# A change to a kernel

A Trainium2 kernel in Tile. Each change is traced through the code before it is run; then its result is given, and at the end why.

## The inputs

From the reference program:

~~~python
D_MODEL = 1024
BATCH = 1
SEQ = 1024
DEPTH = 1
D_MIX = 2 * D_MODEL
D_POOL = D_MIX // 2
D_MLSTM = D_MIX - D_POOL
POOL_WINDOWS = (2, 4, 8, 16)
N_POOL_GROUPS = len(POOL_WINDOWS)
POOL_GROUP_DIM = D_POOL // N_POOL_GROUPS
N_HEADS = 4
HEAD_DIM = D_MLSTM // N_HEADS
QKV_BLOCK = 4
N_QKV_BLOCKS = D_MLSTM // QKV_BLOCK
CONV_WIDTH = 5
CHUNK = 128
N_DIRS = 2
EPS = 1e-6
NEG_INF = -1e30
D_MIX_2 = D_MODEL
HEAD_DIM_2 = 64
W_A = D_MIX_2 // 4
W_B = D_MIX_2 // 4
W_C = D_MIX_2 - W_A - W_B
N_HEADS_A = W_A // HEAD_DIM_2
N_Q_HEADS = W_C // HEAD_DIM_2
GQA_GROUP = 4
N_KV_HEADS = N_Q_HEADS // GQA_GROUP
KV_W = N_KV_HEADS * HEAD_DIM_2
CONV_WIDTH_2 = 31
CONV_PAD = CONV_WIDTH_2 // 2
WINDOW = 128
BLOCK = 128
N_BUCKETS = 32
MAX_DISTANCE = 128
LN_EPS = 1e-5
NEG_INF_2 = -1e30
DEEPNORM_ALPHA = (2 * DEPTH) ** 0.25
DEEPNORM_BETA = (8 * DEPTH) ** -0.25
SPLITS = (W_A, W_A, W_A,
          W_B, W_B, W_B,
          W_C, KV_W, KV_W, W_C)
_drawn_inputs = setup_inputs
def setup_inputs(seed=0):
    out = dict(first_inputs(seed))
    for name, value in second_inputs(seed + 1).items():
        if name != "x":
            out[name + "_2"] = value
    return out
def setup_inputs(seed=0):
    import zlib
    import numpy as np
    out = dict(_drawn_inputs(seed))
    spreads = {}
    factors = {'conv_b': 3.953,
     'ln_in_b_2': 2.77,
     'gmlp_ln_g_2': 8.0,
     'gmlp_ln_b_2': 53.043,
     'b_spatial_2': 6.273,
     'conv_b_2': 8.0,
     'conv_ln_g_2': 8.0,
     'conv_ln_b_2': 39.963,
     'attn_sink_2': 64.0,
     'rel_bias_2': 5.475,
     'post_ln_b_2': 2.737}
    for name, (base, spread) in spreads.items():
        noise = np.random.default_rng([zlib.crc32(name.encode()), seed]).standard_normal(out[name].shape)
        drawn = base * np.exp(spread * noise) if base else spread * noise
        out[name] = __import__('jax').numpy.asarray(drawn.astype(out[name].dtype))
    for name, factor in factors.items():
        out[name] = (out[name] * factor).astype(out[name].dtype)
    return out
~~~

## The kernel

This version passes the check below. Parts that the changes do not touch are left out, as marked.

~~~python
import math
from contextlib import ExitStack
import numpy as np
import concourse.bass as bass
import concourse.tile as tile
from concourse import mybir
F32 = mybir.dt.float32
F32R = mybir.dt.float32r
BF16 = mybir.dt.bfloat16
AF = mybir.ActivationFunctionType
ALU = mybir.AluOpType
DRAM = bass.MemoryType.DRAM
PSUM = bass.MemoryType.PSUM
P = 128
S = 1024
NJ = S // P
D = 1024
KD = D // P
NH = 4
HD = 256
WINDOWS = (2, 4, 8, 16)
NB = 64 // 2
EPS = 1e-6
LN_EPS = 1e-5
BIG = 1e30
ALPHA = 2.0 ** 0.25
GELU_C = math.sqrt(2.0 / math.pi)
V_GIN, V_PSC, V_CB, V_MHW, V_SKIP, V_CW = 0, 8, 16, 24, 32, 40
V_CW2, V_CB2, V_CLG, V_CLB, V_BS, V_EDGE = 80, 142, 144, 146, 148, 152
NV = 212
class Net:
# ... lines 32 to 37 left out
    def pool(self, stack, name, side="left", bufs=1):
        return stack.enter_context(
            self.tc.tile_pool(name=name, bufs=bufs, side=side, reuse_waits="tile")
        )
    def t(self, pool, shape, tag, dt=F32, bufs=None):
        return pool.tile(shape, dt, tag=tag, name=self.name(tag), bufs=bufs)
    def bank(self, tag="b"):
        return self.ps.tile([P, 512], F32, tag=tag, name=self.name(tag))
    def load(self, dst, src):
        self.nc.sync.dma_start(dst, src)
    def split(self, src, hi, lo, lo_eng):
        self.nc.scalar.activation(hi, src, AF.Copy)
        lo_eng.tensor_tensor(lo, src, hi.bitcast(F32), ALU.subtract)
    def mm(self, *args, **kw):
        self.nc.tensor.matmul(*args, **kw)
    def tr(self, out, in_, n=P):
        self.nc.tensor.transpose(out, in_, self.ident[:n, :n])
    def weight(self, src, lo_eng=None):
        raw = self.t(self.ws, [P, KD, P], "raw")
        self.load(raw[:], src)
        hi = self.t(self.ws, [P, KD, P], "whi", F32R)
        lo = self.t(self.ws, [P, KD, P], "wlo", F32R)
        self.split(raw[:], hi[:], lo[:], lo_eng or self.nc.gpsimd)
        return hi, lo
# ... lines 62 to 78 stand in the diff
            out, in_, self.mhalf[:, 0:1].to_broadcast([P, n]), ALU.pow
        )
    def setup(self, stack):
# ... lines 82 to 91 left out
        self.vec = self.t(c, [P, NV], "vec")
# ... lines 93 to 95 left out
        self.hvec = self.t(c, [P, V_BS], "hvec")
        nc.vector.tensor_scalar(self.hvec[:], self.vec[:, 0:V_BS], 0.5, None, ALU.mult)
        d = self.dram
# ... lines 99 to 104 stand in the diff
        self.d_sk = d.tile([KD, P, S], F32, name="d_sk")
        self.d_m = d.tile([2, NJ, NH, P], F32, name="d_m")
        self.d_w = d.tile([2, NJ, NH, P], F32, name="d_w")
        self.d_dc = d.tile([2, NH, NJ], F32, name="d_dc")
        self.d_bias = d.tile([8, P, 512], F32, name="d_bias")
    def bias_rows(self):
        with ExitStack() as st:
            p = self.pool(st, "biasp")
            oh = self.t(p, [33, 512], "oh")
            self.load(oh[:], self.a["onehot"])
            rb = self.t(p, [33, 8], "rb")
            self.nc.vector.memset(rb[32:33, :], -BIG)
            self.load(rb[0:32, :], self.a["rel_bias"])
            b = self.bank()
            self.mm(b[0:8, :], rb[:], oh[:], start=True, stop=True)
            sb = self.t(p, [8, 512], "sb")
            self.nc.vector.tensor_copy(sb[:], b[0:8, :])
            self.load(self.d_bias[:], sb[:, None, :].to_broadcast([8, P, 512]))
# ... lines 123 to 152 left out
    def zgate(self, banks, out):
        nc = self.nc
        for h in range(2):
            sl = slice(h * 512, h * 512 + 512)
            nc.scalar.activation(out[:, sl], banks[h][:], AF.Tanh, scale=0.5)
            nc.vector.scalar_tensor_tensor(
                out[:, sl], out[:, sl], 1.0, banks[h][:], ALU.add, ALU.mult
            )
    def pool_branch(self, uhi, ulo, yhi, ylo):
        nc, a = self.nc, self.a
# ... lines 163 to 176 stand in the diff
                        nc.scalar.activation(
                            u[:, PADL + h * 512 : PADL + h * 512 + 512], banks[h][:], AF.Copy
# ... lines 179 to 185 stand in the diff
                        )
                        cur, step = nxt, step * 2
# ... lines 188 to 214 left out
                for i in range(2):
                    m = 2 * g + i
                    for h in range(2):
# ... lines 218 to 226 left out
                        nc.vector.scalar_tensor_tensor(
                            zz[i][:, sl], b[:], self.hvec[:, V_PSC + m : V_PSC + m + 1], zz[i][:, sl], ALU.mult, ALU.mult
                        )
                    self.split(zz[i][:], yhi[:, m, :], ylo[:, m, :], nc.vector)
# ... lines 231 to 240 stand in the diff
                    self.split(
                        raw[:], hi[:, :, q * P : (q + 1) * P], lo[:, :, q * P : (q + 1) * P], nc.gpsimd
# ... lines 243 to 259 left out
    def mx_branch(self, uhi, ulo, cT, sts, gacc):
        nc, a = self.nc, self.a
        with ExitStack() as st:
# ... lines 263 to 266 left out
            for i in range(KD):
# ... lines 268 to 327 left out
                if i % 2 == 1:
                    h = i // 2
                    for j0 in range(0, NJ, 4):
# ... lines 331 to 339 left out
                                    stop=k == 1,
                                )
# ... lines 342 to 352 stand in the diff
                wz = self.t(p, [P, S], "wz", bufs=2)
                nc.gpsimd.tensor_scalar(
                    wz[:], z[:], self.hvec[:, V_MHW + i : V_MHW + i + 1], 0.0, ALU.mult, ALU.add
                )
                self.load(self.d_wz[i], wz[:])
                nc.vector.scalar_tensor_tensor(
                    z[:], cT[:, i, :], self.hvec[:, V_SKIP + i : V_SKIP + i + 1], z[:], ALU.mult, ALU.mult
                )
                self.load(self.d_sk[i], z[:])
# ... lines 362 to 453 left out
    def ln_head_out(self, p, hs, j):
        nc = self.nc
        st6 = self.t(p, [P, NH, 6], "st6", bufs=2)
        mv = self.t(p, [P, NH, 2], "mv", bufs=2)
        for h in range(NH):
            nc.vector.bn_stats(st6[:, h, :], hs[:, j, h * HD : (h + 1) * HD])
            nc.vector.bn_aggr(mv[:, h, :], st6[:, h, :])
        rs = self.t(p, [P, NH], "rs", bufs=2)
# ... lines 462 to 476 stand in the diff
        self.load(wz[:], self.d_wz[:, :, tk].rearrange("k p t -> p k t"))
        sk = self.t(p, [P, KD, P], "skl", bufs=2)
        self.load(sk[:], self.d_sk[:, :, tk].rearrange("k p t -> p k t"))
        for q in range(2):
# ... lines 481 to 486 left out
            nc.vector.tensor_tensor(wq, b[:], wq, ALU.mult)
            nc.gpsimd.tensor_tensor(o, wq, sq, ALU.add)
# ... lines 489 to 499 stand in the diff
                    j = step if d == 0 else NJ - 1 - step
                    tk = slice(j * P, (j + 1) * P)
                    rcol = [d * 32 + h for h in range(NH)]
# ... lines 503 to 531 left out
                    if step < NJ - 1:
                        cn = self.t(p, [P, D], "cl", bufs=3)
# ... lines 534 to 541 stand in the diff
                        o = b[:, 0 : HD + 1]
                        self.mm(o, pt[:, h, :], vt[:, h, :], start=True, stop=step == 0)
# ... lines 544 to 556 left out
                        rd = self.t(p, [P, 1], "rd", bufs=8)
# ... lines 558 to 564 stand in the diff
                            for k in range(2):
                                sb = self.bank()
# ... lines 567 to 570 left out
                                else:
                                    x = (d * NH + h) * NJ + j
                                    nc.vector.scalar_tensor_tensor(
# ... lines 574 to 576 left out
                                        sb[:, 0 : HD + 1],
                                        ALU.mult,
# ... lines 579 to 585 stand in the diff
        st6 = self.t(p, [P, 2, 6], "ls6", bufs=2)
        mv = self.t(p, [P, 2], "lmv", bufs=2)
        for q in range(2):
            nc.vector.bn_stats(st6[:, q, :], x[:, q * 512 : (q + 1) * 512])
        nc.vector.bn_aggr(mv[:], st6[:].rearrange("p a b -> p (a b)"))
        ve = self.t(p, [P, 1], "lve", bufs=2)
        rs = self.t(p, [P, 1], "lrs", bufs=2)
        nc.vector.tensor_scalar(ve[:], mv[:, 1:2], eps, None, ALU.add)
        self.rsqrt(rs[:], ve[:], 1)
        nc.vector.tensor_scalar(x, x, mv[:, 0:1], rs[:], ALU.subtract, ALU.mult)
    def bcast_row(self, pool, r, tag):
        t = self.t(pool, [P, D], tag)
        self.load(t[:], self.a["rows"][r : r + 1, :].to_broadcast([P, D]))
        return t
    def out_m(self, hs, x2hi, x2lo):
        nc, a = self.nc, self.a
# ... lines 602 to 643 stand in the diff
                for q in range(2):
                    b = self.bank()
# ... lines 646 to 648 left out
                    nc.scalar.activation(x2hi[:, 4 * q : 4 * q + 4, tk], b3, AF.Copy)
# ... lines 650 to 796 stand in the diff
                b = self.bank()
# ... lines 798 to 812 left out
            for q in range(2):
                sl = slice(q * 512, q * 512 + 512)
                for i in range(2):
                    b = self.bank()
# ... lines 817 to 823 stand in the diff
                    )
# ... lines 825 to 831 stand in the diff
        with ExitStack() as st:
            p = self.pool(st, "spa")
            wsT = self.t(p, [P, 4, P], "wsT")
            self.load(wsT[:], a["w_sT"])
            lg = self.t(p, [P, HD], "lg")
# ... lines 837 to 843 stand in the diff
                for q in range(2):
                    raw = self.t(self.ws, [P, KD, P], "raw")
                    self.load(raw[:], a["w_in_2"][16 + 2 * c + q])
                    sl = slice(q * P, (q + 1) * P)
                    self.split(raw[:], hi[:, :, sl], lo[:, :, sl], nc.gpsimd)
                for j in range(NJ):
# ... lines 850 to 866 stand in the diff
                    nc.scalar.activation(t1[:], t1[:], AF.Tanh, scale=GELU_C)
                    nc.vector.scalar_tensor_tensor(o, t1[:], 1.0, z, ALU.add, ALU.mult)
                    if c == 1:
                        st6 = self.t(p, [P, 6], "as6", bufs=2)
                        mv = self.t(p, [P, 2], "amv", bufs=2)
# ... lines 872 to 876 left out
                        self.rsqrt(rs[:], ve[:], 1)
                        nc.vector.tensor_scalar(rs[:], rs[:], 0.5, None, ALU.mult)
# ... lines 879 to 891 stand in the diff
                self.mm(b[:], wsT[:, h, :], gv[:, :, es], start=True, stop=True)
                t = self.t(p, [P, NJ, 64], "st", bufs=2)
# ... lines 894 to 942 stand in the diff
        )
        self.ws = pools
# ... lines 945 to 951 stand in the diff
            ust = ExitStack()
            up = self.pool(ust, "up", side="right")
            uhi = self.t(up, [P, KD, S], "uhi", F32R)
            ulo = self.t(up, [P, KD, S], "ulo", F32R)
# ... lines 956 to 961 stand in the diff
                self.pool_branch(uhi, ulo, yhi, ylo)
# ... lines 963 to 966 left out
            with ExitStack() as st:
                self.wstream(st)
# ... lines 969 to 976 stand in the diff
            hs = self.t(hp, [P, NJ, D], "big")
            xst = ExitStack()
# ... lines 979 to 981 left out
            xp = self.pool(xst, "xp", side="right")
            x2hi = self.t(xp, [P, KD, S], "x2hi", F32R)
# ... lines 984 to 996 stand in the diff
    def arr(n):
# ... lines 998 to 1006 left out
    w2 = mt(arr("w_in_2")[0])
    order = list(range(12, 16)) + [16, 17] + list(range(18, 22)) + list(range(6, 12)) + list(range(0, 6))
# ... lines 1009 to 1028 left out
        right = w - 1 - left
# ... lines 1030 to 1032 left out
    cw = arr("conv_w")[0].reshape(5, KD, P).transpose(2, 1, 0).reshape(P, 40)
# ... lines 1034 to 1074 left out
~~~

## The check

Each version is built for the chip and then run in the instruction-level simulator with its race detector on. The run must end, and the outputs must be finite and agree with the reference within bounds. A version can fail by a data race, a semaphore race, a deadlock, NaN or inf, wrong values, a read of memory that it has not written, or a refusal by the build. The simulator fills memory that was never written with NaN and refuses most reads of bytes that still belong to an earlier tile. Tile gives a tile its slot at its first write; tiles of one tag take their slots in the order in which the code first writes them, while other ready work may be reordered; a deadlock over slots is found when the kernel is built.

## Change 1, to the kernel above

~~~diff
--- before.py
+++ after.py
@@ -62,17 +62,13 @@
     def proj_t(self, src, xhi, xlo, lo_eng=None):
         whi, wlo = self.weight(src, lo_eng)
         banks = [self.bank("pj"), self.bank("pj")]
-        for w, xs in ((whi, (xhi, xlo)), (wlo, (xhi,))):
-            for k in range(KD):
-                for x in xs:
-                    for h in range(2):
-                        self.mm(
-                            banks[h][:],
-                            w[:, k, :],
-                            x[:, k, h * 512 : (h + 1) * 512],
-                            start=(w is whi and x is xhi and k == 0),
-                            stop=(w is wlo and k == KD - 1),
-                        )
+        for h in range(2):
+            sl = slice(h * 512, (h + 1) * 512)
+            n = 0
+            for w, x in ((whi, xhi), (whi, xlo), (wlo, xhi)):
+                for k in range(KD):
+                    self.mm(banks[h][:], w[:, k, :], x[:, k, sl], start=n == 0, stop=n == 3 * KD - 1)
+                    n += 1
         return banks
     def rsqrt(self, out, in_, n):
         self.nc.gpsimd.tensor_tensor(
@@ -99,6 +95,7 @@
         self.d_h = d.tile([S, D], F32, name="d_h")
         self.d_x2 = d.tile([S, D], F32, name="d_x2")
         self.d_q = d.tile([KD, P, S], F32, name="d_q")
+        self.d_qq = d.tile([4, P, S], F32, name="d_qq")
         self.d_v = d.tile([NJ, P, D], F32, name="d_v")
         self.d_c = d.tile([NJ, P, D], F32, name="d_c")
         self.d_wz = d.tile([KD, P, S], F32, name="d_wz")
@@ -163,14 +160,15 @@
         PADL = 8
         with ExitStack() as st:
             p = self.pool(st, "poolb")
-            for g, w in enumerate(WINDOWS):
+            pu = self.pool(st, "poolu")
+            for g, w in reversed(list(enumerate(WINDOWS))):
                 left = (w - 1) // 2
                 right = w - 1 - left
                 phi = self.t(p, [P, 2, S], "phi", F32R, bufs=1)
                 plo = self.t(p, [P, 2, S], "plo", F32R, bufs=1)
                 for i in range(2):
                     banks = self.proj_t(a["w_in"][2 * g + i], uhi, ulo)
-                    u = self.t(p, [P, S + 16], "u", bufs=2)
+                    u = self.t(pu, [P, S + 16], "u", bufs=2)
                     nc.gpsimd.memset(u[:, 0:PADL], 0.0)
                     nc.gpsimd.memset(u[:, PADL + S :], 0.0)
                     for h in range(2):
@@ -179,7 +177,7 @@
                         )
                     cur, n, step = u, S + 16, 1
                     while step < w:
-                        nxt = self.t(p, [P, S + 16], "s", bufs=2)
+                        nxt = self.t(pu, [P, S + 16], "s", bufs=2)
                         n -= step
                         nc.vector.tensor_tensor(
                             nxt[:, 0:n], cur[:, 0:n], cur[:, step : step + n], ALU.add
@@ -231,10 +229,11 @@
     def out_pool(self, yhi, ylo):
         nc, a = self.nc, self.a
         with ExitStack() as st:
-            p = self.pool(st, "outp", side="right")
+            ab = [self.pool(st, f"outp{q}", side="right") for q in range(2)]
+            p = self.pool(st, "outx", side="right")
             for c in range(4):
-                hi = self.t(p, [P, KD, 256], "ohi", F32R, bufs=2)
-                lo = self.t(p, [P, KD, 256], "olo", F32R, bufs=2)
+                hi = self.t(ab[c % 2], [P, KD, 256], f"ohi{c % 2}", F32R)
+                lo = self.t(ab[c % 2], [P, KD, 256], f"olo{c % 2}", F32R)
                 for q in range(2):
                     raw = self.t(self.ws, [P, KD, P], "raw")
                     self.load(raw[:], a["w_out"][0, 2 * c + q])
@@ -342,11 +341,13 @@
                         nc.scalar.activation(
                             sts[:, j0 : j0 + 4, h, :], b[:].rearrange("p (j t) -> p j t", t=P), AF.Copy
                         )
-    def mz_branch(self, uhi, ulo, cT):
+    def mz_branch(self, uhi, ulo, cT, gacc, gsm):
         nc, a = self.nc, self.a
         with ExitStack() as st:
             p = self.pool(st, "mzp")
             for i in range(KD):
+                if i == 2:
+                    self.gates(gacc, gsm)
                 banks = self.proj_t(a["w_in"][24 + i], uhi, ulo)
                 z = self.t(p, [P, S], "mz", bufs=2)
                 self.zgate(banks, z)
@@ -462,15 +463,13 @@
         ve = self.t(p, [P, NH], "ve", bufs=2)
         nc.vector.tensor_scalar(ve[:], mv[:, :, 1], EPS, None, ALU.add)
         self.rsqrt(rs[:], ve[:], NH)
+        nb = self.t(p, [P, NH], "nb", bufs=2)
+        nc.vector.scalar_tensor_tensor(nb[:], mv[:, :, 0], -1.0, rs[:], ALU.mult, ALU.mult)
         hn = self.t(p, [P, D], "hn", bufs=2)
         for h in range(NH):
-            nc.vector.tensor_scalar(
-                hn[:, h * HD : (h + 1) * HD],
-                hs[:, j, h * HD : (h + 1) * HD],
-                mv[:, h, 0:1],
-                rs[:, h : h + 1],
-                ALU.subtract,
-                ALU.mult,
+            sl = slice(h * HD, (h + 1) * HD)
+            nc.scalar.activation(
+                hn[:, sl], hs[:, j, sl], AF.Identity, bias=nb[:, h : h + 1], scale=rs[:, h : h + 1]
             )
         tk = slice(j * P, (j + 1) * P)
         wz = self.t(p, [P, KD, P], "wzl", bufs=2)
@@ -489,11 +488,12 @@
     def mlstm(self, hs, sts):
         nc = self.nc
         with ExitStack() as st:
+            pb = self.pool(st, "mlsb", side="right")
             p = self.pool(st, "mls", side="right")
             C = {}
             for d in range(2):
                 for h in range(NH):
-                    C[d, h] = self.t(p, [P, 2, HD + 1], f"C{d}{h}")
+                    C[d, h] = self.t(pb, [P, 2, HD + 1], f"C{d}{h}")
             done = set()
             for step in range(NJ):
                 for d in range(2):
@@ -534,8 +534,8 @@
                         self.load(cn[:], self.d_c[j])
                         for h in range(NH):
                             sl = slice(h * HD, (h + 1) * HD)
-                            nc.vector.tensor_scalar(
-                                cn[:, sl], cn[:, sl], self.wsN[:, j, rcol[h] : rcol[h] + 1], None, ALU.mult
+                            nc.scalar.activation(
+                                cn[:, sl], cn[:, sl], AF.Copy, scale=self.wsN[:, j, rcol[h] : rcol[h] + 1]
                             )
                     for h in range(NH):
                         b = self.bank("pj")
@@ -558,7 +558,7 @@
                         nc.vector.reciprocal(rd[:], den[:])
                         hsl = hs[:, j, h * HD : (h + 1) * HD]
                         if j not in done:
-                            nc.vector.tensor_scalar(hsl, b[:, 0:HD], rd[:], None, ALU.mult)
+                            nc.scalar.activation(hsl, b[:, 0:HD], AF.Copy, scale=rd[:])
                         else:
                             nc.vector.scalar_tensor_tensor(hsl, b[:, 0:HD], rd[:], hsl, ALU.mult, ALU.add)
                         if step < NJ - 1:
@@ -579,7 +579,7 @@
                                         ALU.add,
                                     )
                     if j in done:
-                        self.ln_head_out(p, hs, j)
+                        self.ln_head_out(pb, hs, j)
                     done.add(j)
     def ln_full(self, p, x, eps):
         nc = self.nc
@@ -602,42 +602,46 @@
         with ExitStack() as st:
             p = self.pool(st, "wm")
             go, g2, b2 = (self.bcast_row(p, r, f"row{r}") for r in range(3))
-            his, los = [], []
-            for c in range(2):
-                hi = self.t(p, [P, KD, 512], f"mhi{c}", F32R)
-                lo = self.t(p, [P, KD, 512], f"mlo{c}", F32R)
+            hp = self.pool(st, "wmh")
+            pw = self.pool(st, "wmw")
+            w4 = self.pool(st, "wm4")
+            def weights(c):
+                hi = self.t(pw, [P, KD, 512], f"mhi{c}", F32R)
+                lo = self.t(pw, [P, KD, 512], f"mlo{c}", F32R)
                 for q in range(4):
-                    raw = self.t(p, [P, KD, P], "raw", bufs=2)
+                    raw = self.t(w4, [P, KD, P], "w4", bufs=5)
                     self.load(raw[:], a["w_out"][1, 4 * c + q])
                     sl = slice(q * P, (q + 1) * P)
                     self.split(raw[:], hi[:, :, sl], lo[:, :, sl], nc.gpsimd if q % 2 else nc.vector)
-                his.append(hi)
-                los.append(lo)
-            for j in (4, 3, 5, 2, 6, 1, 7, 0):
-                tk = slice(j * P, (j + 1) * P)
-                yh = self.t(p, [P, KD, P], "yh", F32R, bufs=1)
-                yl = self.t(p, [P, KD, P], "yl", F32R, bufs=1)
+                return hi, lo
+            def start(j):
+                yh = self.t(w4, [P, KD, P], "w4", F32R, bufs=5)
+                yl = self.t(w4, [P, KD, P], "w4", F32R, bufs=5)
                 y = hs[:, j, :].rearrange("p (k t) -> p k t", t=P)
                 self.split(y, yh[:], yl[:], nc.vector)
-                h = self.t(p, [P, D], "h", bufs=2)
-                self.load(h[:], self.d_h[tk, :])
-                for c in range(2):
-                    b = self.bank("pj")
-                    n = 0
+                h = self.t(hp, [P, D], "h", bufs=2)
+                self.load(h[:], self.d_h[j * P : (j + 1) * P, :])
+                return yh, yl, h
+            def half(c, yh, yl, h):
+                b = self.bank("pj")
+                n = 0
+                hi, lo = ws[c]
+                for yy, w in ((yh, hi), (yh, lo), (yl, hi)):
                     for k in range(KD):
-                        for yy, w in ((yh, his[c]), (yh, los[c]), (yl, his[c])):
-                            self.mm(b[:], yy[:, k, :], w[:, k, :], start=n == 0, stop=n == 3 * KD - 1)
-                            n += 1
-                    sl = slice(c * 512, c * 512 + 512)
-                    nc.vector.tensor_tensor(h[:, sl], h[:, sl], b[:], ALU.add)
-                junk = self.t(p, [P, D], "junk", BF16, bufs=1)
-                ss = self.t(p, [P, 1], "ss", bufs=2)
+                        self.mm(b[:], yy[:, k, :], w[:, k, :], start=n == 0, stop=n == 3 * KD - 1)
+                        n += 1
+                sl = slice(c * 512, c * 512 + 512)
+                nc.vector.tensor_tensor(h[:, sl], h[:, sl], b[:], ALU.add)
+            def finish(j, h):
+                tk = slice(j * P, (j + 1) * P)
+                junk = self.t(hp, [P, D], "junk", BF16, bufs=1)
+                ss = self.t(hp, [P, 1], "ss", bufs=2)
                 nc.scalar.activation(junk[:], h[:], AF.Square, accum_out=ss[:])
                 nc.vector.tensor_scalar(ss[:], ss[:], 1.0 / D, EPS, ALU.mult, ALU.add)
-                r = self.t(p, [P, 1], "r", bufs=2)
+                r = self.t(hp, [P, 1], "r", bufs=2)
                 self.rsqrt(r[:], ss[:], 1)
                 nc.vector.scalar_tensor_tensor(h[:], h[:], r[:], go[:], ALU.mult, ALU.mult)
-                self.ln_full(p, h[:], LN_EPS)
+                self.ln_full(hp, h[:], LN_EPS)
                 nc.gpsimd.tensor_tensor(h[:], h[:], g2[:], ALU.mult)
                 nc.gpsimd.tensor_tensor(h[:], h[:], b2[:], ALU.add)
                 self.load(self.d_x2[tk, :], h[:])
@@ -650,147 +654,64 @@
                     nc.vector.tensor_tensor(
                         x2lo[:, 4 * q : 4 * q + 4, tk], b3, x2hi[:, 4 * q : 4 * q + 4, tk].bitcast(F32), ALU.subtract
                     )
-    def attention(self, xhi, xlo, y2):
+            ws = [weights(0)]
+            order = (4, 3, 5, 2, 1, 0, 6, 7)
+            first = [start(j) for j in order[:2]]
+            for y in first:
+                half(0, *y)
+            ws.append(weights(1))
+            for j, y in zip(order, first):
+                half(1, *y)
+                finish(j, y[2])
+            for j in order[2:]:
+                y = start(j)
+                half(0, *y)
+                half(1, *y)
+                finish(j, y[2])
+    def background(self, gen):
+        self.bg = gen
+    def tick(self, n=None):
+        while self.bg is not None and (n is None or n > 0):
+            try:
+                next(self.bg)
+            except StopIteration:
+                self.bg = None
+            if n is not None:
+                n -= 1
+    def conf_front(self, p, xhi, xlo, acc):
         nc, a = self.nc, self.a
-        with ExitStack() as st:
-            p = self.pool(st, "att")
-            bias = self.t(p, [P, 8, 384], "bias")
-            d = self.d_bias[:]
-            self.load(
-                bias[:], bass.AP(tensor=d.tensor, offset=d.offset + 127, ap=[[511, P], [P * 512, 8], [1, 384]])
-            )
-            sink = self.t(p, [P, 8], "sink")
-            self.load(sink[:], a["sink"][None, :].to_broadcast([P, 8]))
-            kT = self.t(p, [P, 2, S], "kT")
-            banks = self.proj_t(a["w_in_2"][4], xhi, xlo)
+        yps = []
+        for i in range(2):
+            tb = self.t(p, [P, S], "tb", bufs=1)
+            banks = self.proj_t(a["w_in_2"][12 + i], xhi, xlo)
             for h in range(2):
-                sl = slice(h * 512, h * 512 + 512)
-                for kv in range(2):
-                    src = banks[h][kv * 64 : kv * 64 + 64, :]
-                    nc.scalar.activation(kT[0:64, kv, sl], src, AF.Copy)
-                    nc.vector.tensor_copy(kT[64:128, kv, sl], src)
-            vT = self.t(p, [P, S], "vT")
-            vn = self.t(p, [P, NJ, P], "vn")
-            banks = self.proj_t(a["w_in_2"][5], xhi, xlo)
+                nc.scalar.activation(tb[:, h * 512 : h * 512 + 512], banks[h][:], AF.Tanh, scale=0.5)
+            yp = self.t(p, [P, S + 30], f"yp{i}", bufs=1)
+            nc.gpsimd.memset(yp[:, 0:15], 0.0)
+            nc.gpsimd.memset(yp[:, S + 15 :], 0.0)
+            banks = self.proj_t(a["w_in_2"][10 + i], xhi, xlo)
             for h in range(2):
-                nc.scalar.activation(vT[:, h * 512 : h * 512 + 512], banks[h][:], AF.Copy)
-            for q in range(2):
-                b = self.bank()
-                for n in range(4):
-                    self.tr(b[:, n * P : (n + 1) * P], vT[:, (4 * q + n) * P : (4 * q + n + 1) * P])
-                nc.scalar.activation(vn[:, 4 * q : 4 * q + 4, :], b[:].rearrange("p (n c) -> p n c", c=P), AF.Copy)
-            qT = self.t(p, [P, 4, S], "qT")
-            sg = self.t(p, [P, 4, S], "sg")
-            for i in range(4):
-                banks = self.proj_t(a["w_in_2"][i], xhi, xlo)
-                for h in range(2):
-                    nc.scalar.activation(qT[:, i, h * 512 : h * 512 + 512], banks[h][:], AF.Copy, scale=0.125)
-            for i in range(4):
-                banks = self.proj_t(a["w_in_2"][6 + i], xhi, xlo)
-                self.zgate(banks, sg[:, i, :])
-            for n in range(NJ):
-                tq = slice(n * P, (n + 1) * P)
-                k0 = max(n - 1, 0) * P
-                k1 = min(n + 2, NJ) * P
-                nk = k1 - k0
-                bo = k0 - (n - 1) * P
-                mx = self.t(p, [P, 8], "mx", bufs=2)
-                sm = self.t(p, [P, 8], "sm", bufs=2)
-                nm = self.t(p, [P, 8], "nm", bufs=2)
-                sc = []
-                for h in range(8):
-                    b = self.bank("pj")
-                    pr = slice((h % 2) * 64, (h % 2) * 64 + 64)
-                    self.mm(b[:, 0:nk], qT[pr, h // 2, tq], kT[pr, h // 4, k0:k1], start=True, stop=True)
-                    s = self.t(p, [P, 384], "s", bufs=9)
-                    nc.vector.tensor_tensor_reduce(
-                        out=s[:, 0:nk],
-                        in0=b[:, 0:nk],
-                        in1=bias[:, h, bo : bo + nk],
-                        scale=1.0,
-                        scalar=-BIG,
-                        op0=ALU.add,
-                        op1=ALU.max,
-                        accum_out=mx[:, h : h + 1],
-                    )
-                    sc.append(s)
-                nc.vector.tensor_tensor(mx[:], mx[:], sink[:], ALU.max)
-                nc.vector.tensor_scalar(nm[:], mx[:], -1.0, None, ALU.mult)
-                es = self.t(p, [P, 8], "es", bufs=2)
-                nc.vector.tensor_tensor(es[:], sink[:], mx[:], ALU.subtract)
-                nc.scalar.activation(es[:], es[:], AF.Exp)
-                ob = self.bank()
-                for h in range(8):
-                    s = sc[h]
-                    nc.scalar.activation(
-                        s[:, 0:nk], s[:, 0:nk], AF.Exp, bias=nm[:, h : h + 1], accum_out=sm[:, h : h + 1]
-                    )
-                    b = self.bank()
-                    nb = nk // P
-                    for q in range(nb):
-                        self.tr(b[:, q * P : (q + 1) * P], s[:, q * P : (q + 1) * P])
-                    pT = self.t(p, [P, 384], "pT", bufs=3)
-                    if h % 2:
-                        nc.scalar.activation(pT[:, 0:nk], b[:, 0:nk], AF.Copy)
-                    else:
-                        nc.vector.tensor_copy(pT[:, 0:nk], b[:, 0:nk])
-                    kv = h // 4
-                    for q in range(nb):
-                        self.mm(
-                            ob[:, h * 64 : h * 64 + 64],
-                            pT[:, q * P : (q + 1) * P],
-                            vn[:, k0 // P + q, kv * 64 : kv * 64 + 64],
-                            start=q == 0,
-                            stop=q == nb - 1,
-                        )
-                nc.vector.tensor_tensor(sm[:], sm[:], es[:], ALU.add)
-                rd = self.t(p, [P, 8], "rd", bufs=2)
-                nc.vector.reciprocal(rd[:], sm[:])
-                nc.vector.tensor_scalar(rd[:], rd[:], 0.5, None, ALU.mult)
-                on = self.t(p, [P, 8, 64], "on", bufs=2)
-                nc.vector.tensor_tensor(
-                    on[:],
-                    ob[:].rearrange("p (h e) -> p h e", e=64),
-                    rd[:, :, None].to_broadcast([P, 8, 64]),
-                    ALU.mult,
+                nc.vector.scalar_tensor_tensor(
+                    yp[:, 15 + h * 512 : 527 + h * 512], tb[:, h * 512 : h * 512 + 512], 1.0, banks[h][:], ALU.add, ALU.mult
                 )
-                o2 = on[:].rearrange("p h e -> p (h e)")
-                b = self.bank()
-                for i in range(4):
-                    self.tr(b[:, i * P : (i + 1) * P], o2[:, i * P : (i + 1) * P])
-                nc.vector.tensor_tensor(
-                    y2[:, 4:8, tq], b[:].rearrange("p (i t) -> p i t", t=P), sg[:, :, tq], ALU.mult
-                )
-    def conformer(self, xhi, xlo, y2):
-        nc, a = self.nc, self.a
-        with ExitStack() as st:
-            p = self.pool(st, "conf")
-            acc = self.t(p, [P, 2, S], "acc")
-            bgt = self.t(p, [P, 2, S], "bgt")
+            yps.append(yp)
+        def conv():
             for i in range(2):
-                tb = self.t(p, [P, S], "tb", bufs=1)
-                banks = self.proj_t(a["w_in_2"][12 + i], xhi, xlo)
-                for h in range(2):
-                    nc.scalar.activation(tb[:, h * 512 : h * 512 + 512], banks[h][:], AF.Tanh, scale=0.5)
-                yp = self.t(p, [P, S + 30], "yp", bufs=1)
-                nc.gpsimd.memset(yp[:, 0:15], 0.0)
-                nc.gpsimd.memset(yp[:, S + 15 :], 0.0)
-                banks = self.proj_t(a["w_in_2"][10 + i], xhi, xlo)
-                for h in range(2):
-                    nc.vector.scalar_tensor_tensor(
-                        yp[:, 15 + h * 512 : 527 + h * 512], tb[:, h * 512 : h * 512 + 512], 1.0, banks[h][:], ALU.add, ALU.mult
-                    )
                 cw = V_CW2 + 31 * i
                 nc.vector.tensor_scalar(
-                    acc[:, i, :], yp[:, 0:S], self.hvec[:, cw : cw + 1], self.vec[:, V_CB2 + i : V_CB2 + i + 1], ALU.mult, ALU.add
+                    acc[:, i, :], yps[i][:, 0:S], self.hvec[:, cw : cw + 1], self.vec[:, V_CB2 + i : V_CB2 + i + 1], ALU.mult, ALU.add
                 )
+                yield
                 for k in range(1, 31):
                     nc.vector.scalar_tensor_tensor(
-                        acc[:, i, :], yp[:, k : k + S], self.hvec[:, cw + k : cw + k + 1], acc[:, i, :], ALU.mult, ALU.add
-                    )
-            for i in range(2):
-                banks = self.proj_t(a["w_in_2"][14 + i], xhi, xlo)
-                self.zgate(banks, bgt[:, i, :])
+                        acc[:, i, :], yps[i][:, k : k + S], self.hvec[:, cw + k : cw + k + 1], acc[:, i, :], ALU.mult, ALU.add
+                    )
+                    yield
+        self.background(conv())
+    def conf_back(self, acc, y2):
+        nc = self.nc
+        with ExitStack() as st:
+            p = self.pool(st, "conf")
             mv = self.t(p, [P, NJ, 2], "cmv")
             yn = self.t(p, [P, NJ, HD], "yn")
             for j in range(NJ):
@@ -817,7 +738,7 @@
                     for j in range(4):
                         self.tr(b[:, j * P : (j + 1) * P], yn[:, 4 * q + j, i * P : (i + 1) * P])
                     z = self.t(p, [P, 512], "cz", bufs=2)
-                    th = self.t(p, [P, 512], "cth", bufs=2)
+                    th = self.t(p, [P, 512], "cth", bufs=1)
                     gl, bl = V_CLG + i, V_CLB + i
                     nc.scalar.activation(
                         z[:], b[:], AF.Identity, scale=hg[:, gl : gl + 1], bias=hg[:, bl : bl + 1]
@@ -825,7 +746,7 @@
                     nc.scalar.activation(th[:], z[:], AF.Tanh)
                     nc.vector.scalar_tensor_tensor(z[:], th[:], 1.0, z[:], ALU.add, ALU.mult)
                     nc.vector.scalar_tensor_tensor(
-                        y2[:, 2 + i, sl], z[:], 0.5, bgt[:, i, sl], ALU.mult, ALU.mult
+                        y2[:, 2 + i, sl], z[:], 0.5, y2[:, 2 + i, sl], ALU.mult, ALU.mult
                     )
     def spatial(self, xhi, xlo, y2):
         nc, a = self.nc, self.a
@@ -837,7 +758,8 @@
             lb = self.t(p, [P, HD], "lb")
             self.load(lg[:], a["rows"][5:6, 0:HD].to_broadcast([P, HD]))
             self.load(lb[:], a["rows"][5:6, HD : 2 * HD].to_broadcast([P, HD]))
-            bufs = [self.t(p, [P, NJ, HD], f"ga{c}") for c in range(3)]
+            gu = self.t(p, [P, NJ, HD], "gu")
+            gv = self.t(p, [P, NJ, HD], "gv")
             for c in (1, 0, 2):
                 hi = self.t(p, [P, KD, HD], "ahi", F32R, bufs=1)
                 lo = self.t(p, [P, KD, HD], "alo", F32R, bufs=1)
@@ -850,17 +772,19 @@
                     tk = slice(j * P, (j + 1) * P)
                     b = self.bank("pj")
                     n = 0
-                    for k in range(KD):
-                        for x, w in ((xhi, hi), (xhi, lo), (xlo, hi)):
+                    for x, w in ((xhi, hi), (xhi, lo), (xlo, hi)):
+                        for k in range(KD):
                             self.mm(b[:, 0:HD], x[:, k, tk], w[:, k, :], start=n == 0, stop=n == 3 * KD - 1)
                             n += 1
-                    o = bufs[c][:, j, :]
                     z = b[:, 0:HD]
+                    t1 = self.t(p, [P, HD], "g1", bufs=3)
                     if c == 2:
-                        nc.scalar.activation(o, z, AF.Tanh, scale=0.5)
-                        nc.vector.scalar_tensor_tensor(o, o, 1.0, z, ALU.add, ALU.mult)
+                        nc.scalar.activation(t1[:], z, AF.Tanh, scale=0.5)
+                        nc.vector.scalar_tensor_tensor(t1[:], t1[:], 1.0, z, ALU.add, ALU.mult)
+                        nc.gpsimd.tensor_tensor(gu[:, j, :], gu[:, j, :], t1[:], ALU.mult)
+                        self.tick(1)
                         continue
-                    t1 = self.t(p, [P, HD], "g1", bufs=2)
+                    o = (gu, gv)[c][:, j, :]
                     nc.scalar.activation(t1[:], z, AF.Square)
                     nc.vector.tensor_scalar(t1[:], t1[:], 0.044715, 1.0, ALU.mult, ALU.add)
                     nc.vector.tensor_tensor(t1[:], t1[:], z, ALU.mult)
@@ -879,13 +803,7 @@
                         nc.vector.tensor_scalar(o, o, mv[:, 0:1], rs[:], ALU.subtract, ALU.mult)
                         nc.gpsimd.tensor_tensor(o, o, lg[:], ALU.mult)
                         nc.gpsimd.tensor_tensor(o, o, lb[:], ALU.add)
-            gu, gv, gg = bufs
-            nc.gpsimd.tensor_tensor(
-                gg[:].rearrange("p j c -> p (j c)"),
-                gg[:].rearrange("p j c -> p (j c)"),
-                gu[:].rearrange("p j c -> p (j c)"),
-                ALU.mult,
-            )
+                    self.tick(1)
             for h in range(4):
                 b = self.bank()
                 es = slice(h * 64, h * 64 + 64)
@@ -894,49 +812,176 @@
                 nc.vector.tensor_scalar(
                     t[:].rearrange("p j e -> p (j e)"), b[:], self.vec[:, V_BS + h : V_BS + h + 1], 0.25, ALU.add, ALU.mult
                 )
-                nc.vector.tensor_tensor(gg[:, :, es], t[:], gg[:, :, es], ALU.mult)
+                nc.vector.tensor_tensor(gu[:, :, es], t[:], gu[:, :, es], ALU.mult)
             for i in range(2):
                 for q in range(2):
                     b = self.bank()
                     for j in range(4):
-                        self.tr(b[:, j * P : (j + 1) * P], gg[:, 4 * q + j, i * P : (i + 1) * P])
+                        self.tr(b[:, j * P : (j + 1) * P], gu[:, 4 * q + j, i * P : (i + 1) * P])
                     nc.scalar.activation(y2[:, i, q * 512 : q * 512 + 512], b[:], AF.Copy)
-    def out_2(self, y2):
+    def att_proj(self, xhi, xlo, kh, kl, vn):
         nc, a = self.nc, self.a
         with ExitStack() as st:
-            p = self.pool(st, "w2", side="right")
-            his, los = [], []
+            p = self.pool(st, "attq")
+            banks = self.proj_t(a["w_in_2"][4], xhi, xlo)
+            for h in range(2):
+                sl = slice(h * 512, h * 512 + 512)
+                for kv in range(2):
+                    r = slice(kv * 64, kv * 64 + 64)
+                    o = slice(64 - kv * 64, 128 - kv * 64)
+                    nc.scalar.activation(kh[r, kv, sl], banks[h][r, :], AF.Copy)
+                    nc.vector.tensor_tensor(kl[r, kv, sl], banks[h][r, :], kh[r, kv, sl].bitcast(F32), ALU.subtract)
+                    nc.scalar.activation(kh[o, kv, sl], banks[h][r, :], AF.Copy)
+                    nc.vector.tensor_tensor(kl[o, kv, sl], banks[h][r, :], kh[r, kv, sl].bitcast(F32), ALU.subtract)
+            self.tick(4)
+            vT = self.t(p, [P, S], "qs", bufs=2)
+            banks = self.proj_t(a["w_in_2"][5], xhi, xlo)
+            for h in range(2):
+                nc.scalar.activation(vT[:, h * 512 : h * 512 + 512], banks[h][:], AF.Copy)
+            for q in range(2):
+                b = self.bank()
+                for n in range(4):
+                    self.tr(b[:, n * P : (n + 1) * P], vT[:, (4 * q + n) * P : (4 * q + n + 1) * P])
+                nc.scalar.activation(vn[:, 4 * q : 4 * q + 4, :], b[:].rearrange("p (n c) -> p n c", c=P), AF.Copy)
+            self.tick(5)
+            for i in range(4):
+                banks = self.proj_t(a["w_in_2"][i], xhi, xlo)
+                qT = self.t(p, [P, S], "qs", bufs=2)
+                for h in range(2):
+                    nc.scalar.activation(qT[:, h * 512 : h * 512 + 512], banks[h][:], AF.Copy, scale=0.125)
+                self.load(self.d_qq[i], qT[:])
+                self.tick(6)
+    def att_block(self, p, n, bias, sink, kh, kl, vn, y2):
+        nc = self.nc
+        tq = slice(n * P, (n + 1) * P)
+        k0 = max(n - 1, 0) * P
+        k1 = min(n + 2, NJ) * P
+        nk = k1 - k0
+        nb = nk // P
+        bo = k0 - (n - 1) * P
+        ql = self.t(p, [P, 4, P], "ql", bufs=2)
+        self.load(ql[:], self.d_qq[:, :, tq].rearrange("i p t -> p i t"))
+        qe = self.t(p, [P, 4, P], "qe", F32R, bufs=2)
+        qo = self.t(p, [P, 4, P], "qo", F32R, bufs=2)
+        lo, up = slice(0, 64), slice(64, 128)
+        nc.scalar.activation(qe[lo], ql[lo], AF.Copy)
+        nc.scalar.activation(qo[up], ql[up], AF.Copy)
+        nc.vector.tensor_tensor(qe[up], ql[lo], qe[lo].bitcast(F32), ALU.subtract)
+        nc.vector.tensor_tensor(qo[lo], ql[up], qo[up].bitcast(F32), ALU.subtract)
+        mx = self.t(p, [P, 8], "mx", bufs=2)
+        sm = self.t(p, [P, 8], "sm", bufs=2)
+        nm = self.t(p, [P, 8], "nm", bufs=2)
+        es = self.t(p, [P, 8], "es", bufs=2)
+        rd = self.t(p, [P, 8], "rd", bufs=2)
+        ob = self.bank("pj")
+        for g in range(2):
+            gs = slice(4 * g, 4 * g + 4)
+            sc = []
+            for h in range(4 * g, 4 * g + 4):
+                b = self.bank()
+                st, hr = (qe, lo) if h % 2 == 0 else (qo, up)
+                self.mm(b[:, 0:nk], st[:, h // 2, :], kh[:, g, k0:k1], start=True, stop=False)
+                self.mm(b[:, 0:nk], st[hr, h // 2, :], kl[hr, g, k0:k1], start=False, stop=True)
+                s = self.t(p, [P, 384], "s", bufs=6)
+                nc.vector.tensor_tensor_reduce(
+                    out=s[:, 0:nk],
+                    in0=b[:, 0:nk],
+                    in1=bias[:, h, bo : bo + nk],
+                    scale=1.0,
+                    scalar=-BIG,
+                    op0=ALU.add,
+                    op1=ALU.max,
+                    accum_out=mx[:, h : h + 1],
+                )
+                sc.append(s)
+            nc.vector.tensor_tensor(mx[:, gs], mx[:, gs], sink[:, gs], ALU.max)
+            nc.vector.tensor_scalar(nm[:, gs], mx[:, gs], -1.0, None, ALU.mult)
+            nc.vector.tensor_tensor(es[:, gs], sink[:, gs], mx[:, gs], ALU.subtract)
+            nc.scalar.activation(es[:, gs], es[:, gs], AF.Exp)
+            for h in range(4 * g, 4 * g + 4):
+                s = sc[h - 4 * g]
+                nc.scalar.activation(
+                    s[:, 0:nk], s[:, 0:nk], AF.Exp, bias=nm[:, h : h + 1], accum_out=sm[:, h : h + 1]
+                )
+                b = self.bank()
+                for q in range(nb):
+                    self.tr(b[:, q * P : (q + 1) * P], s[:, q * P : (q + 1) * P])
+                pT = self.t(p, [P, 384], "pT", bufs=3)
+                if h % 2:
+                    nc.scalar.activation(pT[:, 0:nk], b[:, 0:nk], AF.Copy)
+                else:
+                    nc.vector.tensor_copy(pT[:, 0:nk], b[:, 0:nk])
+                for q in range(nb):
+                    self.mm(
+                        ob[:, h * 64 : h * 64 + 64],
+                        pT[:, q * P : (q + 1) * P],
+                        vn[:, k0 // P + q, g * 64 : g * 64 + 64],
+                        start=q == 0,
+                        stop=q == nb - 1,
+                    )
+        nc.vector.tensor_tensor(sm[:], sm[:], es[:], ALU.add)
+        nc.vector.reciprocal(rd[:], sm[:])
+        nc.vector.tensor_scalar(rd[:], rd[:], 0.5, None, ALU.mult)
+        on = self.t(p, [P, 8, 64], "on", bufs=2)
+        nc.vector.tensor_tensor(
+            on[:], ob[:].rearrange("p (h e) -> p h e", e=64), rd[:, :, None].to_broadcast([P, 8, 64]), ALU.mult
+        )
+        o2 = on[:].rearrange("p h e -> p (h e)")
+        b = self.bank()
+        for i in range(4):
+            self.tr(b[:, i * P : (i + 1) * P], o2[:, i * P : (i + 1) * P])
+        nc.vector.tensor_tensor(
+            y2[:, 4:8, tq], b[:].rearrange("p (i t) -> p i t", t=P), y2[:, 4:8, tq], ALU.mult
+        )
+    def att_out(self, kh, kl, vn, y2):
+        nc, a = self.nc, self.a
+        with ExitStack() as st:
+            p = self.pool(st, "att")
+            bias = self.t(p, [P, 8, 384], "bias")
+            d = self.d_bias[:]
+            self.load(
+                bias[:], bass.AP(tensor=d.tensor, offset=d.offset + 127, ap=[[511, P], [P * 512, 8], [1, 384]])
+            )
+            sink = self.t(p, [P, 8], "sink")
+            self.load(sink[:], a["sink"][None, :].to_broadcast([P, 8]))
+            r = self.pool(st, "w2", side="right")
+            ws = []
             for c in range(2):
-                hi = self.t(p, [P, KD, 512], f"fhi{c}", F32R)
-                lo = self.t(p, [P, KD, 512], f"flo{c}", F32R)
+                hi = self.t(r, [P, KD, 512], f"fhi{c}", F32R)
+                lo = self.t(r, [P, KD, 512], f"flo{c}", F32R)
                 for q in range(4):
-                    raw = self.t(self.ws, [P, KD, P], "raw")
+                    raw = self.t(r, [P, KD, P], "w4", bufs=4)
                     self.load(raw[:], a["w_out_2"][4 * c + q])
                     sl = slice(q * P, (q + 1) * P)
-                    self.split(raw[:], hi[:, :, sl], lo[:, :, sl], nc.gpsimd if q % 2 else nc.vector)
-                his.append(hi)
-                los.append(lo)
-            pg, pb = self.bcast_row(p, 3, "row3"), self.bcast_row(p, 4, "row4")
-            for j in range(NJ):
+                    self.split(raw[:], hi[:, :, sl], lo[:, :, sl], nc.gpsimd)
+                ws.append((hi, lo))
+            pg, pb = self.bcast_row(r, 3, "row3"), self.bcast_row(r, 4, "row4")
+            def out(j):
                 tk = slice(j * P, (j + 1) * P)
-                yh = self.t(p, [P, KD, P], "yh", F32R, bufs=2)
-                yl = self.t(p, [P, KD, P], "yl", F32R, bufs=2)
-                self.split(y2[:, :, tk], yh[:], yl[:], nc.vector)
-                x = self.t(p, [P, D], "x2l", bufs=3)
+                yh = self.t(r, [P, KD, P], "w4", F32R, bufs=4)
+                yl = self.t(r, [P, KD, P], "w4", F32R, bufs=4)
+                self.split(y2[:, :, tk], yh[:], yl[:], nc.gpsimd)
+                x = self.t(r, [P, D], "x2l", bufs=2)
                 self.load(x[:], self.d_x2[tk, :])
                 for c in range(2):
                     b = self.bank("pj")
                     n = 0
-                    for k in range(KD):
-                        for yy, w in ((yh, his[c]), (yh, los[c]), (yl, his[c])):
+                    hi, lo = ws[c]
+                    for yy, w in ((yh, hi), (yh, lo), (yl, hi)):
+                        for k in range(KD):
                             self.mm(b[:], yy[:, k, :], w[:, k, :], start=n == 0, stop=n == 3 * KD - 1)
                             n += 1
                     sl = slice(c * 512, c * 512 + 512)
                     nc.vector.scalar_tensor_tensor(x[:, sl], x[:, sl], ALPHA, b[:], ALU.mult, ALU.add)
-                self.ln_full(p, x[:], LN_EPS)
+                self.ln_full(r, x[:], LN_EPS)
                 nc.vector.tensor_tensor(x[:], x[:], pg[:], ALU.mult)
                 nc.gpsimd.tensor_tensor(x[:], x[:], pb[:], ALU.add)
                 self.load(self.out[tk, :], x[:])
+            for n in range(NJ):
+                self.att_block(p, n, bias, sink, kh, kl, vn, y2)
+                if n > 0:
+                    out(n - 1)
+            out(NJ - 1)
     def wstream(self, stack):
         pools = stack.enter_context(
             self.tc.tile_pool(name=self.name("ws"), bufs=2, side="left", reuse_waits="tile")
@@ -945,7 +990,6 @@
     def build(self):
         with ExitStack() as top:
             self.setup(top)
-            self.bias_rows()
             gsm_st = ExitStack()
             gsm = self.pool(gsm_st, "gsm")
             gacc = self.t(gsm, [P, NJ, 16], "gacc")
@@ -956,6 +1000,7 @@
             with ExitStack() as st:
                 self.wstream(st)
                 self.front(uhi, ulo)
+                self.bias_rows()
                 yp = self.pool(st, "yp")
                 yhi = self.t(yp, [P, KD, S], "yhi", F32R)
                 ylo = self.t(yp, [P, KD, S], "ylo", F32R)
@@ -969,8 +1014,7 @@
                 cp = self.pool(st, "cp")
                 cT = self.t(cp, [P, KD, S], "cT")
                 self.mx_branch(uhi, ulo, cT, sts, gacc)
-                self.gates(gacc, gsm)
-                self.mz_branch(uhi, ulo, cT)
+                self.mz_branch(uhi, ulo, cT, gacc, gsm)
             ust.close()
             hst = ExitStack()
             hp = self.pool(hst, "hp", side="right")
@@ -984,13 +1028,26 @@
             x2lo = self.t(xp, [P, KD, S], "x2lo", F32R)
             self.out_m(hs, x2hi, x2lo)
             y2 = self.t(hp, [P, KD, S], "big")
-            with ExitStack() as st:
-                self.wstream(st)
-                self.attention(x2hi, x2lo, y2)
-                self.conformer(x2hi, x2lo, y2)
-                self.spatial(x2hi, x2lo, y2)
+            with ExitStack() as keep:
+                kp = self.pool(keep, "attk")
+                kh = self.t(kp, [P, 2, S], "kh", F32R)
+                kl = self.t(kp, [P, 2, S], "kl", F32R)
+                vn = self.t(kp, [P, NJ, P], "vn")
+                with ExitStack() as st:
+                    cf = self.pool(st, "confa")
+                    acc = self.t(cf, [P, 2, S], "acc")
+                    self.wstream(st)
+                    self.conf_front(cf, x2hi, x2lo, acc)
+                    self.spatial(x2hi, x2lo, y2)
+                    self.att_proj(x2hi, x2lo, kh, kl, vn)
+                    self.tick()
+                    for i in range(2):
+                        self.zgate(self.proj_t(self.a["w_in_2"][14 + i], x2hi, x2lo), y2[:, 2 + i, :])
+                    self.conf_back(acc, y2)
+                    for i in range(4):
+                        self.zgate(self.proj_t(self.a["w_in_2"][6 + i], x2hi, x2lo), y2[:, 4 + i, :])
                 xst.close()
-                self.out_2(y2)
+                self.att_out(kh, kl, vn, y2)
             hst.close()
 def _layout(i):
     f = np.float32
~~~

### Trace

1. Hunks in order.
 - `proj_t`: the loop becomes h, then (w, x), then k, over two "pj" banks.
 - DRAM gains `d_qq`.
 - `pool_branch`: reversed windows; tags "u" and "s" move to pool `pu`.
 - `out_pool`: ohi/olo get per-parity pools.
 - `mz_branch`: `gates` is called at i == 2.
 - `ln_head_out`: Identity with bias `nb`. `mlstm`: pool `pb`, ACT scaling.
 - `out_m`: tag "w4" with 5 slots and split start/half/finish.
 - Conformer: split into front, generator and back.
 - `spatial`: gg folded into gu.
 - Attention: split into `att_proj`, `att_block` and `att_out`.
 - `bias_rows` moves after `front`; `build` is reordered.

2. `proj_t`. For h=0, n runs 0..23: start at n=0 (whi, xhi, k=0), stop at n=23 (wlo, xhi, k=7). Then h=1 does the same in its own bank. These are the three products of the old code. Each bank sees one start, so no start clears another open group. The same holds for `half`, `out` and `spatial`.

3. `pool_branch` reversed. Does anything count across groups? The lines before the loop are all printed (`nc, a`, `PADL`, the pools), and none initialises a counter. `m = 2 * g + i` uses g itself. For w=16, step 1, 2, 4, 8 takes four "s" tiles in 2 slots. Each `nxt` is written while only `cur` is needed, so tile k+2 waits on tile k, whose reader is already issued. No cycle. `out_pool`: c=2 reuses ab[0] after the c=0 readers; Tile adds that wait.

4. `gates` at i == 2. The gates consume gacc, complete since `mx_branch`, and `mz_branch` prints no read of their results. `mlstm` reads `wsN` later. The body of `gates` is left out. Its pool now stands beside 16 KiB of mz/wz, with u 64, cT 32, sts 16 and ws 24 KiB; far from the limit.

5. `ln_head_out`: nb = (mean * -1) * rs, and Identity gives rs*x - mean*rs, equal to (x-mean)*rs. `nb` is written before its readers. The ACT copies with `scale=rd[:]` and the wsN column use [P,1] operands; the Trainium skill's ScalarE page allows per-partition pointers for scale and bias. An ACT read of PSUM is legal.

6. `out_m` slots: can "w4" deadlock? `weights(0)` takes raw 0..3, each freed by its split. `start(4)` and `start(3)` take yh, yl, yh, yl: four held until `half(1)`. `half(1)` needs `weights(1)`, whose four raws need a slot. The fifth is free and each raw is released by its own split, so they pass one at a time. "h" has 2 slots, both held, and the third h comes after `finish(3)`. In the middle, `start(5)` needs two slots and finds them free. Last trip j=7 is the same. `ws` is assigned before `half` is called.

7. `out_m` space. Left: rows 12288, h 8192, junk 2048, small tiles about 448, weights 65536, w4 20480 = 108992. Right: big 32768, x2hi/x2lo 65536 = 98304. Sum 207296 against about 208 KiB (about 212,800), leaving about 5,500. vec 848 and hvec 608, with ident 512, leave about 3.5 KB for the constants left out.

8. Conformer/spatial space. attk 8192+8192+4096 = 20480. confa 8192+4096+2*4224 = 20736. ws 24576. spa: wsT 2048, lg/lb 2048, gu/gv 16384, ahi/alo 16384, g1 3072, small 256, st 4096 = 44288. With the right side's 98304 the total is 208384; about 4,400 remain, less about 1968 of known constants, so about 2.4 KB. Setup lines are omitted, so this cannot be closed fully; nothing printed exceeds it.

9. Generator. `background(conv())` is set before any tick. It has 31 yields per i, 62 in all. Ticks: spatial 3*8=24, then 4, 5 and 4*6=24, total 57; `self.tick()` drains the rest before `conf_back` reads acc. yp0 and yp1 have separate tags, and cf stays open until after. The accumulation on acc keeps code order through its read-write dependence.

10. `spatial`: c order is 1, 0, 2. c=0 fills gu before c=2 multiplies it. The `(gu, gv)[c]` index is reached only for c<2. GpSimd takes t1 and gu, both SBUF. The factor 0.25 stays.

11. K layout. kv=0: r=0:64, o=64:128. kv=1: r=64:128, o=0:64. kh holds the rounded K on both halves. kl on both halves is banks[r]-kh[r]; both inputs start at r, one PSUM and one SBUF. All 128 partitions of kh and kl are written for each kv.

12. Q layout. qe[lo] is the hi part of the even head and qe[up] its remainder; qo[up] and qo[lo] mirror it for odd heads. Head 0: qe[:,0] against kh[:,0] over 128 rows gives qh*kh + ql*kh, then the 64-row matmul adds qh*kl. Head 5: qo[:,2], g=1, hr=up, kl[up,1]. Head 7: tile 3, g=1. Correct. SBUF inputs share starts: ql[lo] with qe[lo], ql[up] with qo[up].

13. Do the 128-row and 64-row matmuls collide in one bank? The Trainium skill's PSUM page reports the collision for different row tiles of one tiling mode. Here the second is a smaller tile over rows the first occupies, and the skill says MATMULs complete in program order. The described case does not arise.

14. Attention blocks. n=0: k0=0, k1=256, bo=128. n=3: nk=384, bo=0. n=7: k0=768, k1=1024, nk=256, bo=0. s has 6 slots with 4 held; group 1's third s waits for a group 0 s, whose users precede it. Each head's ob group finishes before the next start in code order. `d_qq` is fully written for i=0..3 before reading, and Tile tracks that.

15. y2. `spatial` writes 0,1; zgate writes 2,3 before `conf_back` multiplies them, and 4..7 before `att_block`. `out(n-1)` reads columns finished by block n-1. In w2, raws then yh/yl cycle through 4 slots without a held cycle. d_bias is written after `front`, long before `att_out`.

16. Weighing: no printed line gives a fault. The riskiest new access is the packed score matmul reading kh and qe/qo over 128 partitions, closed by the four writes to complementary halves. The remaining risk is the tight space in step 8. The forecast is a pass.

Verdict before the run: it passes the check (chance of passing: 80 in 100).

### Result

The version passed the check.

## Why change 1 passed

A near version deadlocked:

~~~text
DeadlockException: Deadlock detected!
Tile h_1103_6188 (needed by I-6189, InstDMACopy from kernel.py::47) is waiting for a slot of tag 'h' of pool 'wmh' (bufs=2); all of that tag's slots are held by h_1069_5986, h_1072_5992.
Tile w4_1077_6048 (needed by I-6049, InstDMACopy from kernel.py::47) is waiting for a slot of tag 'w4' of pool 'wm4' (bufs=4); all of that tag's slots are held by w4_1067_5982, w4_1068_5983, w4_1070_5988, w4_1071_5989.
If the tiles on a line above must be live at the same time, raise bufs= for their tag or give some of them another tag.
  line 1128, in kernel: with tile.TileContext(nc) as tc:
~~~

From that version to this one:

~~~diff
--- before.py
+++ after.py
@@ -610,5 +610,5 @@
                 lo = self.t(pw, [P, KD, 512], f"mlo{c}", F32R)
                 for q in range(4):
-                    raw = self.t(w4, [P, KD, P], "w4", bufs=4)
+                    raw = self.t(w4, [P, KD, P], "w4", bufs=5)
                     self.load(raw[:], a["w_out"][1, 4 * c + q])
                     sl = slice(q * P, (q + 1) * P)
@@ -616,6 +616,6 @@
                 return hi, lo
             def start(j):
-                yh = self.t(w4, [P, KD, P], "w4", F32R, bufs=4)
-                yl = self.t(w4, [P, KD, P], "w4", F32R, bufs=4)
+                yh = self.t(w4, [P, KD, P], "w4", F32R, bufs=5)
+                yl = self.t(w4, [P, KD, P], "w4", F32R, bufs=5)
                 y = hs[:, j, :].rearrange("p (k t) -> p k t", t=P)
                 self.split(y, yh[:], yl[:], nc.vector)
~~~

The easiest place to break is tag "w4" in `out_m`, shared by the raw weights and by `yh`/`yl`. `first = [start(j) for j in order[:2]]` holds four w4 tiles until `half(1, *y)`. That half reads `ws[1]`, which `ws.append(weights(1))` builds from four further raw tiles, also "w4". With `bufs=5` one slot stays free. Each raw is last read by its own split, so the four raws can pass through that slot one at a time, and `half(1)` then frees the activations.

The near version differs only in `bufs=4`. Its message shows all four slots of 'w4' held by w4_1067, w4_1068, w4_1070 and w4_1071. By the code's naming order these are very likely the two `yh`/`yl` pairs, and w4_1077 the first raw of `weights(1)`. The raw waits for the pairs, and the pairs wait for matmuls that need the raw. The 'h' line follows from this: both slots are held by the two started blocks, which cannot reach `finish`, so the third h, likely that of `start(5)`, waits too.

The deciding rule comes from the message and the check's slot rule: a tile needs a free slot of its tag at its first write. Tile found the cycle while building, so no program would reach a chip.

The trace in hindsight. The forecast was right. Step 6 decided it: it counted four held tiles, the free fifth slot and the raws passing through it, and it kept the third h behind `finish(3)`. The near run confirms that four slots do not suffice. 

Steps 4, 7 and 8 rested on left-out lines: the body of `gates` and the constants of `setup`. The build's acceptance settles their space doubts. The simulator pass settles the values of steps 11 and 12 for the test's inputs. How the 128-row and 64-row matmuls of step 13 behave on silicon is not run.

To carry over. When prefetched operands and a later weight load share one pool tag, count the tiles still held when that load starts. At least one slot must be left if the held tiles are released only by work that needs the load.
